# A change to a kernel

A Trainium2 kernel in raw Bass. Each change is traced through the code before it is run; then its result is given, and at the end why.

## The inputs

From the reference program:

~~~python
D_MODEL = 1024
BATCH = 1
SEQ = 256
DEPTH = 4
N_MIXERS = 3
FOX_HEADS = 16
FOX_HEAD_DIM = D_MODEL // FOX_HEADS
Q_BLOCK = 128
S5_GROUP = 16
S5_GROUPS = D_MODEL // S5_GROUP
S5_STATE = 64
SCAN_CHUNK = 128
POOL_WINDOWS = (2, 4, 8, 16)
POOL_GROUP = D_MODEL // len(POOL_WINDOWS)
D_FF = ((8 * D_MODEL + 3 * 256 - 1) // (3 * 256)) * 256
DN_ALPHA = (2.0 * DEPTH) ** 0.25
DN_BETA = (8.0 * DEPTH) ** -0.25
LN_EPS = 1e-5
N_FOX = (DEPTH + 2) // 3
N_S5 = (DEPTH + 1) // 3
N_POOL = DEPTH // 3
kernel_name = "fox_s5_pool_interleaved_deepnorm"
_drawn_inputs = setup_inputs
def setup_inputs(seed: int = 0) -> dict:
    key = jax.random.key(seed)
    ks = jax.random.split(key, 32)
    f32 = jnp.float32
    def nrm(k, shape, sc):
        return jax.random.normal(k, shape, f32) * sc
    d = D_MODEL
    a_im_base = math.pi * jnp.arange(S5_STATE, dtype=f32)
    return {
        "x": nrm(ks[0], (BATCH, SEQ, d), 1.0),
        "ln_g": 1.0 + nrm(ks[1], (DEPTH, 2, d), 0.02),
        "ln_b": nrm(ks[2], (DEPTH, 2, d), 0.02),
        "fox_w_qkv": nrm(ks[3], (N_FOX, d, 3 * d), d ** -0.5),
        "fox_w_f": nrm(ks[4], (N_FOX, d, FOX_HEADS), 0.1 * d ** -0.5),
        "fox_b_f": jax.random.uniform(ks[5], (N_FOX, FOX_HEADS), f32, 1.0, 6.0),
        "fox_w_o": nrm(ks[6], (N_FOX, d, d), DN_BETA * d ** -0.5),
        "s5_w_in": nrm(ks[7], (N_S5, d, d), d ** -0.5),
        "s5_a_re": -0.5 + nrm(ks[8], (N_S5, S5_GROUPS, S5_STATE), 0.01),
        "s5_a_im": a_im_base + nrm(ks[9], (N_S5, S5_GROUPS, S5_STATE), 0.01),
        "s5_log_dt": jax.random.uniform(ks[10], (N_S5, S5_GROUPS), f32, math.log(1e-3), math.log(1e-1)),
        "s5_b_re": nrm(ks[11], (N_S5, S5_GROUPS, S5_STATE, S5_GROUP), (2 * S5_GROUP) ** -0.5),
        "s5_b_im": nrm(ks[12], (N_S5, S5_GROUPS, S5_STATE, S5_GROUP), (2 * S5_GROUP) ** -0.5),
        "s5_c_re": nrm(ks[13], (N_S5, S5_GROUPS, S5_GROUP, S5_STATE), S5_STATE ** -0.5),
        "s5_c_im": nrm(ks[14], (N_S5, S5_GROUPS, S5_GROUP, S5_STATE), S5_STATE ** -0.5),
        "s5_d": nrm(ks[15], (N_S5, d), 1.0),
        "s5_w_glu": nrm(ks[16], (N_S5, d, 2 * d), DN_BETA * d ** -0.5),
        "s5_b_glu": nrm(ks[17], (N_S5, 2 * d), 0.02),
        "pool_w_in": nrm(ks[18], (N_POOL, d, d), d ** -0.5),
        "pool_w_grp": nrm(ks[19], (N_POOL, len(POOL_WINDOWS), POOL_GROUP, POOL_GROUP), POOL_GROUP ** -0.5),
        "pool_scale": 1.0 + nrm(ks[20], (N_POOL, d), 0.02),
        "pool_w_out": nrm(ks[21], (N_POOL, d, d), DN_BETA * d ** -0.5),
        "ffn_w1": nrm(ks[22], (DEPTH, d, D_FF), d ** -0.5),
        "ffn_w3": nrm(ks[23], (DEPTH, d, D_FF), d ** -0.5),
        "ffn_w2": nrm(ks[24], (DEPTH, D_FF, d), DN_BETA * D_FF ** -0.5),
    }
def setup_inputs(seed=0):
    import zlib
    import numpy as np
    out = dict(_drawn_inputs(seed))
    spreads = {}
    factors = {'fox_w_f': 37.087,
     's5_a_re': 64.0,
     's5_a_im': 64.0,
     's5_log_dt': 64.0,
     's5_b_re': 64.0,
     's5_b_im': 64.0,
     's5_c_re': 64.0,
     's5_c_im': 64.0,
     's5_b_glu': 28.294,
     'pool_scale': 76.324}
    for name, (base, spread) in spreads.items():
        noise = np.random.default_rng([zlib.crc32(name.encode()), seed]).standard_normal(out[name].shape)
        drawn = base * np.exp(spread * noise) if base else spread * noise
        out[name] = __import__('jax').numpy.asarray(drawn.astype(out[name].dtype))
    for name, factor in factors.items():
        out[name] = (out[name] * factor).astype(out[name].dtype)
    return out
~~~

## The kernel

This version passes the check below. Parts that the changes do not touch are left out, as marked.

~~~python
from contextlib import ExitStack
import numpy as np
import concourse.bass as bass
from concourse import mybir
F32 = mybir.dt.float32
F32R = mybir.dt.float32r
I32 = mybir.dt.int32
ALU = mybir.AluOpType
ACT = mybir.ActivationFunctionType
AX_X = mybir.AxisListType.X
P = 128
SEQ = 256
D = 1024
KC = D // P
TM = SEQ // P
HALF = 512
DEPTH = 4
D_FF = 2816
FCH = D_FF // P
HEADS, HD = 16, 64
PAIRS = HEADS // 2
GROUPS, GC, ST = 64, 16, 64
# ... lines 23 to 25 left out
ALPHA = (2.0 * DEPTH) ** 0.25
# ... lines 27 to 29 left out
SPL = 3
T_FOX = KC + 2 * PAIRS + KC
T_S5 = KC + 2 * KC
T_POOL = KC + 2 + KC
T_FFN = 3 * FCH
MIXERS = ("fox", "s5", "pool", "fox")
MIX_TILES = {"fox": T_FOX, "s5": T_S5, "pool": T_POOL}
# ... lines 37 to 48 left out
TWO_PI = (6.28125, 0.0019350051879882812, 3.019916e-07)
MAGIC = 12582912.0
# ... lines 51 to 65 left out
def build(nc, t, layers=DEPTH, last_ffn=True):
# ... lines 67 to 72 left out
    n_ln = 2 * layers
    with ExitStack() as ctx:
        def sb(name, shape, dt=F32):
            return ctx.enter_context(nc.sbuf_tensor(name, shape, dt))
        def sem(name):
            return ctx.enter_context(nc.semaphore(name))
        bank = [ctx.enter_context(nc.psum_tensor(f"bank{i}", [P, HALF], F32)) for i in range(8)]
        cst = sb("cst", [P, C_N])
        raw = sb("raw", [P, RAW, D])
        whi = sb("whi", [P, SPL, D], F32R)
        wlo = sb("wlo", [P, SPL, D], F32R)
        x_tm = sb("x_tm", [P, TM, D])
        xhi = sb("xhi", [P, KC, SEQ], F32R)
        xlo = sb("xlo", [P, KC, SEQ], F32R)
        silu = sb("silu", [P, SEQ])
        hval = sb("hval", [P, SEQ])
        hhi = sb("hhi", [P, 2, SEQ], F32R)
        hlo = sb("hlo", [P, 2, SEQ], F32R)
        ln_col = sb("ln_col", [P, 2, 2 * DEPTH, KC])
        stats = sb("stats", [P, TM, 2, 6])
# ... lines 93 to 98 stand in the diff
        bf = sb("bf", [HEADS, 2])
# ... lines 100 to 108 left out
        ohi, olo = overlay(("ohi", [P, KC, SEQ], F32R), ("olo", [P, KC, SEQ], F32R))
        cosT, sinT = overlay(("cosT", [P, GROUPS, NBLK], F32), ("sinT", [P, GROUPS, NBLK], F32))
        sb("held", [P, 2 * KC * SEQ])
        qa, ka, vt, sc, pT, zg, ones = overlay(
            ("qa", [KQ, HEADS, SEQ], F32), ("ka", [KQ, HEADS, SEQ], F32), ("vt", [P, TM, D], F32),
            ("sc", [P, 2, 3 * P], F32), ("pT", [P, 2, 3 * P], F32), ("zg", [HEADS, 4, SEQ], F32), ("ones", [HEADS, SEQ], F32))
# ... lines 115 to 118 left out
        res = slot[0][:, :].rearrange("p (m d) -> p m d", m=TM)
        xval = slot[4][:, :].rearrange("p (b c) -> p b c", b=4)
        gb = slot[2][:, :].rearrange("p (k d) -> p k d", k=2)
        raw_landed = [sem(f"raw_landed{i}") for i in range(RAW)]
        w_hi, w_lo, w_used = sem("w_hi"), sem("w_lo"), sem("w_used")
# ... lines 124 to 131 stand in the diff
        dve_own, act_own, pool_own = sem("dve_own"), sem("act_own"), sem("pool_own")
        stored = sem("stored")
        gate_ps, gate_z, gate_l, ka_rows, qa_rows = sem("gate_ps"), sem("gate_z"), sem("gate_l"), sem("ka_rows"), sem("qa_rows")
        v_sb, q_sb, k_sb = sem("v_sb"), sem("q_sb"), sem("k_sb")
        s_ps, s_sb, e_sb, p_sb = sem("s_ps"), sem("s_sb"), sem("e_sb"), sem("p_sb")
        pT_ps, pT_sb, o_ps, ohi_sb, olo_sb = sem("pT_ps"), sem("pT_sb"), sem("o_ps"), sem("ohi_sb"), sem("olo_sb")
        prm_act, prm_dve = sem("prm_act"), sem("prm_dve")
# ... lines 139 to 146 left out
        glu_ps, sig_sb, glu_sb = sem("glu_ps"), sem("sig_sb"), sem("glu_sb")
# ... lines 148 to 190 left out
        def _(pool):
# ... lines 192 to 199 left out
            def step(ins):
                own[0] += 1
                ins.then_inc(pool_own, 1)
                pool.wait_ge(pool_own, own[0])
# ... lines 204 to 214 left out
                def r(i, n=1):
                    return slot[0][:, i * G:(i + n) * G]
# ... lines 217 to 282 left out
            for l in range(layers):
# ... lines 284 to 293 left out
                for k in range(2):
# ... lines 295 to 298 left out
                    for q in range(2):
                        pool.dma_start(gb[:, q, :], t["ln_row"][q, n].partition_broadcast(P)).then_inc(gb_landed, 16)
                    if n == 1 and layers > 1:
                        s5_tables()
                    pool.wait_ge(gb_landed, 32 * (n + 1))
# ... lines 304 to 310 stand in the diff
        @block.scalar
        def _(act):
            nxt = [0]
            own = [0]
            def step(ins):
                own[0] += 1
                ins.then_inc(act_own, 1)
                act.wait_ge(act_own, own[0])
            def hi(c, k=0):
                act.wait_ge(raw_landed[c % RAW], 16 * (c // RAW + 1) + 16 * k)
                if c >= SPL:
                    act.wait_ge(w_used, c - SPL + 1 + RAW * k)
                nc.scalar.activation(whi[:, c % SPL, :], raw[:, c % RAW, :], ACT.Copy).then_inc(w_hi, 1)
            def hi_to(c):
# ... lines 325 to 340 stand in the diff
                E0 = FCH * l
# ... lines 342 to 357 left out
                act.wait_ge(w_used, T0 + 3 * c)
                nc.scalar.activation(silu[:, :], bank[4][:, 0:SEQ], ACT.Silu).then_inc(silu_ready, 1)
# ... lines 360 to 366 stand in the diff
                act.wait_ge(gate_z, f + 1)
                step(nc.scalar.activation(zg[:, 2, :], zg[:, 1, :], ACT.Exp, scale=-1.0))
# ... lines 369 to 374 stand in the diff
                E1 = PAIRS * f
                E2 = HEADS * f
                for j in range(PAIRS + 2):
# ... lines 378 to 391 left out
                    if 1 <= j <= PAIRS:
                        for s in range(2):
# ... lines 394 to 396 left out
                            nc.scalar.activation(sc[:, s, P:3 * P], sc[:, s, P:3 * P], ACT.Exp, scale=0.125,
                                                 bias=smx[:, s, 3:4], accum_out=smx[:, s, 5:6]).then_inc(e_sb, 1)
# ... lines 399 to 405 stand in the diff
                for c in range(KC):
                    hi_to(T0 + c + 2)
                    act.wait_ge(wb_ps, 2 * c + 1)
                    nc.scalar.copy(BT[:, 8 * c:8 * c + 4, :], bank[4 + (2 * c) % 4][:, :].rearrange("p (g n) -> p g n", g=4)).then_inc(bt_sb, 1)
# ... lines 410 to 447 left out
                for b in range(4):
                    act.wait_ge(yT_ps, b + 1)
# ... lines 450 to 462 stand in the diff
                act.wait_ge(pads_zero, 1)
                for c in range(KC):
                    hi_to(T0 + c + 2)
                    act.wait_ge(w_used, T0 + c + 1)
# ... lines 467 to 474 left out
                for c in range(2):
                    hi_to(T0 + KC + c + 2)
                    for e in range(4):
                        q = 4 * c + e
                        if e < 3:
                            act.wait_ge(pg_ps, 3 * c + e + 1)
# ... lines 481 to 494 stand in the diff
                kind = MIXERS[l]
# ... lines 496 to 498 left out
                elif kind == "s5":
# ... lines 500 to 512 stand in the diff
            own = [0]
            V = nc.vector
            def step(ins):
                own[0] += 1
                ins.then_inc(dve_own, 1)
                dve.wait_ge(dve_own, own[0])
            def lo(c, k=0):
                dve.wait_ge(w_hi, c + 1 + RAW * k)
                V.tensor_tensor(wlo[:, c % SPL, :], raw[:, c % RAW, :], whi[:, c % SPL, :].bitcast(F32), ALU.subtract).then_inc(w_lo, 1)
            def lo_to(c):
# ... lines 523 to 576 stand in the diff
                def gate(c, k=0):
                    dve.wait_ge(silu_ready, E0 + c + 1 + 2 * k)
                    dve.wait_ge(w_used, T0 + 3 * c + (1 if c else 2) + RAW * k)
# ... lines 580 to 595 left out
                chunk(FCH - 2)
# ... lines 597 to 609 stand in the diff
                step(V.memset(ones[:, :], 1.0))
                dve.wait_ge(gate_l, f + 1)
                step(V.scalar_tensor_tensor(zg[:, 1, :], zg[:, 2, :], 8.0, zg[:, 3, :], ALU.mult, ALU.add))
                step(V.tensor_tensor_scan(zg[:, 0, :], ones[:, :], zg[:, 1, :], 0.0, ALU.mult, ALU.add))
# ... lines 614 to 619 stand in the diff
                for j in range(PAIRS + 2):
# ... lines 621 to 643 left out
                            V.tensor_scalar(smx[:, s, 2:4], smx[:, s, 0:2], -0.125, None, ALU.mult).then_inc(s_sb, 1)
# ... lines 645 to 651 stand in the diff
                step(V.tensor_scalar(a, a, MAGIC, None, ALU.subtract))
                step(V.tensor_scalar(a, a, -127.0, 128.0, ALU.max, ALU.min))
                step(V.scalar_tensor_tensor(b, a, -LN2_HI, x, ALU.mult, ALU.add))
                step(V.scalar_tensor_tensor(b, a, -LN2_LO, b, ALU.mult, ALU.add))
                step(V.tensor_scalar(ci.bitcast(I32), a, 127.0, float(1 << 23), ALU.add, ALU.mult))
                step(V.tensor_scalar(y, b, EXP_C[0], None, ALU.mult))
                for cf in EXP_C[1:] + [1.0]:
                    step(V.scalar_tensor_tensor(y, y, cf, b, ALU.add, ALU.mult))
                step(V.tensor_scalar(y, y, 1.0, None, ALU.add))
                step(V.tensor_tensor(y, y, ci, ALU.mult))
            def cmul(yr, yi, ar, ai, br, bi, t1, t2):
                step(V.tensor_tensor(t1, ar, br, ALU.mult))
                step(V.tensor_tensor(t2, ai, bi, ALU.mult))
                step(V.tensor_tensor(yr, t1, t2, ALU.subtract))
# ... lines 666 to 693 stand in the diff
                    lo_to(T0 + c + 2)
                    dve.wait_ge(wb_ps, 2 * c + 2)
                    V.tensor_copy(BT[:, 8 * c + 4:8 * c + 8, :], bank[5 + (2 * c) % 4][:, :].rearrange("p (g n) -> p g n", g=4)).then_inc(bt_sb2, 1)
                dve.wait_ge(x_ready, TM * 2 * l)
# ... lines 698 to 700 left out
                def r(i):
                    return slot[4][:, i * G:(i + 1) * G]
# ... lines 703 to 745 left out
                for j in range(4):
# ... lines 747 to 750 left out
                    V.tensor_tensor(Hs[:, q, 1:NBLK], rot[:, q, 0:NBLK - 1], tmp0[:, q, 0:NBLK - 1], ALU.add).then_inc(hs_sb, 1)
                dve.wait_ge(y_ps, 4)
                step(V.memset(ones_row, 1.0))
                for b in range(4):
# ... lines 755 to 768 stand in the diff
# ... lines 769 to 794 left out
                V.tensor_tensor(olo[:, c - 1, :], slot[3][:, ((c - 1) % 2) * SEQ:((c - 1) % 2 + 1) * SEQ], ohi[:, c - 1, :].bitcast(F32), ALU.subtract).then_inc(plo_sb, 1)
                for c in range(2):
                    lo_to(T0 + KC + c + 2)
                    for e in range(4):
# ... lines 799 to 836 stand in the diff
                    ins = mm(dst, wl, bhi[:, kc, :], start=False, stop=(i == len(chunks) - 1))
                return ins
            def tm(c, a_hi, a_lo, banks, first, last, done=None):
                s = c % SPL
                for m in range(TM):
                    cols = slice(m * P, (m + 1) * P)
                    for j in range(2):
                        mm(banks[2 * m + j][:, :], a_hi[:, cols], whi[:, s, j * HALF:(j + 1) * HALF], start=first, stop=False)
                    for j in range(2):
                        mm(banks[2 * m + j][:, :], a_hi[:, cols], wlo[:, s, j * HALF:(j + 1) * HALF], start=False, stop=False)
                    for j in range(2):
                        ins = mm(banks[2 * m + j][:, :], a_lo[:, cols], whi[:, s, j * HALF:(j + 1) * HALF], start=False, stop=last)
# ... lines 849 to 870 stand in the diff
                acc = bank[0:4]
                def up(c, k=0, first=False):
                    t0 = T0 + (3 * c - 1 if not first else 0)
# ... lines 874 to 893 stand in the diff
                down(0, first=True)
                up(2)
                down(1)
                with pe.Fori(0, (FCH - 4) // 2) as k:
                    up(3, k)
                    down(2, k)
# ... lines 900 to 918 stand in the diff
                        pe.wait_ge(w_lo, tq + 1)
# ... lines 920 to 950 left out
                    if j >= 2:
# ... lines 952 to 954 left out
                        for s in range(2):
# ... lines 956 to 959 left out
                            ins = mm(o[dst, P:SEQ], vt[:, 1, h * HD:(h + 1) * HD], pT[:, s, SEQ:3 * P], start=False, stop=True)
# ... lines 961 to 980 stand in the diff
# ... lines 981 to 1034 left out
                T1 = T0 + KC
# ... lines 1036 to 1042 stand in the diff
                    for c in range(KC):
                        pe.wait_ge(w_lo, T1 + j * KC + c + 1)
                        def done(m, ins):
                            if m == 0:
                                ins.then_inc(glu_ps, 1)
                        ins = tm(T1 + j * KC + c, ohi[:, c, :], olo[:, c, :], banks, False, c == KC - 1, done if c == KC - 1 else None)
# ... lines 1049 to 1060 stand in the diff
                    pe.wait_ge(w_lo, T1 + c + 1)
                    for gl in range(2):
                        gi = 2 * c + gl
                        pe.wait_ge(plo_sb, 2 * gi + 2)
                        for e in range(2):
# ... lines 1066 to 1072 left out
                            else:
# ... lines 1074 to 1083 stand in the diff
            n = 0
# ... lines 1085 to 1101 left out
    def fm(a, c):
        tiles.append(a[:, c * P:(c + 1) * P].reshape(KC, P, P).transpose(1, 0, 2).reshape(P, D))
    def tm(a, kc):
        tiles.append(a[kc * P:(kc + 1) * P, :])
    seen = {"fox": 0, "s5": 0, "pool": 0}
    for l, kind in enumerate(MIXERS):
# ... lines 1108 to 1149 left out
    are, aim, ldt = w["s5_a_re"][0], w["s5_a_im"][0], w["s5_log_dt"][0]
    br, bi = w["s5_b_re"][0], w["s5_b_im"][0]
    cr, ci = (w[k][0].transpose(0, 2, 1) for k in ("s5_c_re", "s5_c_im"))
    ldt = np.broadcast_to(ldt[:, None], are.shape)
# ... lines 1154 to 1181 left out
~~~

## The check

Each version is built for the chip and then run in the instruction-level simulator with its race detector on. The run must end, and the outputs must be finite and agree with the reference within bounds. A version can fail by a data race, a semaphore race, a deadlock, NaN or inf, wrong values, a read of memory that it has not written, or a refusal by the build. The simulator fills memory that was never written with NaN and refuses most reads of bytes that still belong to an earlier tile.

## Change 1, to the kernel above

~~~diff
--- before.py
+++ after.py
@@ -93,6 +93,7 @@
         mv = sb("mv", [P, TM, 2])
         std = sb("std", [P, TM, 1])
         rstd = sb("rstd", [P, TM, 1])
+        nmr = sb("nmr", [P, 1])
         slot = [sb(f"slot{i}", [P, 2 * D]) for i in range(5)]
         smx = sb("smx", [P, 2, 8])
         wf = sb("wf", [P, 2, KC, HEADS])
@@ -124,8 +125,10 @@
         small_landed = sem("small_landed")
         later_landed, x_landed, bglu_landed = sem("later_landed"), sem("x_landed"), sem("bglu_landed")
         sub_done = sem("sub_done")
-        var_ready, std_ready, xn_ready = sem("var_ready"), sem("std_ready"), sem("xn_ready")
-        xnT_ready, xval_ready, xhi_ready, xT_ready = sem("xnT_ready"), sem("xval_ready"), sem("xhi_ready"), sem("xT_ready")
+        var_ready, std_ready, rstd_ready = sem("var_ready"), sem("std_ready"), sem("rstd_ready")
+        xn_ready = [sem("xn0_ready"), sem("xn1_ready")]
+        xval_ready = [sem("xval_dve"), sem("xval_act")]
+        xnT_ready, xhi_ready, xT_ready = sem("xnT_ready"), sem("xhi_ready"), sem("xT_ready")
         gb_landed, x_ready = sem("gb_landed"), sem("x_ready")
         silu_ready = sem("silu_ready")
         h_ready, hhi_ready, hlo_ready = sem("h_ready"), sem("hhi_ready"), sem("hlo_ready")
@@ -304,7 +307,7 @@
                     if n == n_ln - 1:
                         break
                     for m in range(TM):
-                        pool.wait_ge(xn_ready, TM * n + m + 1)
+                        pool.wait_ge(xn_ready[m], n + 1)
                         step(TT(x_tm[:, m, :], res[:, m, :], gb[:, 0, :], ALU.mult))
                         TT(x_tm[:, m, :], x_tm[:, m, :], gb[:, 1, :], ALU.add).then_inc(x_ready, 1)
                     n += 1
@@ -325,16 +328,31 @@
                 while nxt[0] <= min(c, n_tiles - 1):
                     hi(nxt[0])
                     nxt[0] += 1
-            def ln(n, nexttile):
+            def ln(n, ahead):
                 if n >= 0:
                     nc.scalar.preload_act_table(ACT.Sqrt)
                     for m in range(TM):
                         act.wait_ge(var_ready, TM * n + m + 1)
                         nc.scalar.activation(std[:, m, :], mv[:, m, 1:2], ACT.Sqrt, bias=cst[:, C_EPS:C_EPS + 1]).then_inc(std_ready, 1)
+                        if m == 0 and n < n_ln - 1:
+                            act.wait_ge(rstd_ready, n + 1)
+                            nc.scalar.activation(res[:, 0, :], res[:, 0, :], ACT.Identity, scale=rstd[:, 0, :], bias=nmr[:, :]).then_inc(xn_ready[0], 1)
                     if n == n_ln - 1:
                         return
+                hi_to(ahead)
                 for b in range(4):
-                    act.wait_ge(xval_ready, 4 * (n + 1) + b + 1)
+                    if b % 2:
+                        act.wait_ge(xnT_ready, 4 * (n + 1) + b + 1)
+                        for q in range(2):
+                            cols = slice(q * SEQ, (q + 1) * SEQ)
+                            k = 2 * b + q
+                            if n < 0:
+                                ins = nc.scalar.copy(xval[:, b, cols], bank[4 + b][:, cols])
+                            else:
+                                ins = nc.scalar.activation(xval[:, b, cols], bank[4 + b][:, cols], ACT.Identity,
+                                                           scale=ln_col[:, 0, n, k:k + 1], bias=ln_col[:, 1, n, k:k + 1])
+                        ins.then_inc(xval_ready[1], 1)
+                    act.wait_ge(xval_ready[b % 2], 2 * (n + 1) + b // 2 + 1)
                     nc.scalar.activation(xhi[:, 2 * b:2 * b + 2, :], xval[:, b, :].rearrange("p (k t) -> p k t", k=2), ACT.Copy).then_inc(xhi_ready, 1)
             def ffn(l):
                 T0 = starts[l] + MIX_TILES[MIXERS[l]]
@@ -360,7 +378,7 @@
                 act.wait_ge(h_ready, E0 + c + 1)
                 nc.scalar.activation(hhi[:, c % 2, :], hval[:, :], ACT.Copy).then_inc(hhi_ready, 1)
                 nxt[0] = T0 + T_FFN - 1
-                hi_to(T0 + T_FFN + 1)
+                hi_to(T0 + T_FFN)
             def fox(l, f):
                 T0 = starts[l]
                 hi_to(T0 + 2)
@@ -369,6 +387,9 @@
                 nc.scalar.activation(zg[:, 2, :], zg[:, 2, :], ACT.Ln, bias=1.0).then_inc(gate_l, 1)
                 for c in range(KC):
                     hi_to(T0 + c + 2)
+                if l == 0 and layers > 1:
+                    act.wait_ge(prm_dve, 1)
+                    nc.scalar.activation(slot[0][:, 6 * GROUPS:8 * GROUPS], slot[0][:, 4 * GROUPS:6 * GROUPS], ACT.Sin).then_inc(prm_act, 1)
                 for j in range(2):
                     act.wait_ge(w_used, T0 + KC)
                     nc.scalar.copy(vt[:, 0, j * HALF:(j + 1) * HALF], bank[j][:, :]).then_inc(v_sb, 1)
@@ -399,7 +420,7 @@
                     if j >= 2:
                         act.wait_ge(o_ps, E1 + j - 1)
                         nc.scalar.copy(ohi[:, j - 2, :], bank[2 + j % 2][:, 0:SEQ]).then_inc(ohi_sb, 1)
-                for c in range(KC):
+                for c in range(KC - 1):
                     hi_to(T0 + KC + 2 * PAIRS + c + 2)
             def s5(l):
                 T0 = starts[l]
@@ -450,13 +471,13 @@
                     nc.scalar.copy(ohi[:, 2 * b:2 * b + 2, :], bank[4 + b][:, :].rearrange("p (k t) -> p k t", k=2)).then_inc(yhi_sb, 1)
                 for j in range(2):
                     for c in range(KC):
-                        hi_to(T0 + KC + j * KC + c + 2)
+                        hi_to(min(T0 + KC + j * KC + c + 2, T0 + T_S5))
                     for m in range(TM):
                         if m == 0:
                             act.wait_ge(glu_ps, j + 1)
                         else:
                             act.wait_ge(w_used, T0 + KC + (j + 1) * KC)
-                        nc.scalar.activation(slot[1][:, (2 * j + m) * HALF:(2 * j + m + 1) * HALF], bank[4 * j + 2 * m + 1][:, :], ACT.Sigmoid).then_inc(sig_sb, 1)
+                        nc.scalar.activation(slot[1][:, (2 * j + m) * HALF:(2 * j + m + 1) * HALF], bank[4 - 4 * j + 2 * m + 1][:, :], ACT.Sigmoid).then_inc(sig_sb, 1)
             def poolmix(l):
                 T0 = starts[l]
                 act.wait_ge(later_landed, 16 * len(LATER))
@@ -481,14 +502,10 @@
                         else:
                             act.wait_ge(w_used, T0 + KC + c + 1)
                         nc.scalar.activation(xhi[:, q, :], bank[4 + q % 4][:, 0:SEQ], ACT.Copy, scale=pscale[:, q:q + 1]).then_inc(zhi_sb, 1)
-                for c in range(KC):
+                for c in range(KC - 1):
                     hi_to(T0 + KC + 2 + c + 2)
             act.wait_ge(small_landed, 16 * len(FIRST))
-            if layers > 1:
-                act.wait_ge(prm_dve, 1)
-                nc.scalar.activation(slot[0][:, 6 * GROUPS:8 * GROUPS], slot[0][:, 4 * GROUPS:6 * GROUPS], ACT.Sin).then_inc(prm_act, 1)
-            hi_to(1)
-            ln(-1, 0)
+            ln(-1, 2)
             n = 0
             f = 0
             for l in range(layers):
@@ -500,13 +517,15 @@
                     s5(l)
                 else:
                     poolmix(l)
-                ln(n, 0)
+                end = starts[l] + MIX_TILES[kind]
+                ln(n, end + 1)
                 ffn(l)
-                ln(n + 1, 0)
+                ln(n + 1, end + T_FFN + 2)
                 n += 2
-            act.wait_ge(x_ready, 2 * (n_ln - 1) + TM)
-            act.dma_start(t["out"].rearrange("(m p) d -> p m d", m=TM), x_tm[:, :, :]).then_inc(stored, 16)
-            act.wait_ge(stored, 16)
+            for m in range(TM):
+                act.wait_ge(x_ready, TM * (n_ln - 1) + m + 1)
+                act.dma_start(t["out"][m * P:(m + 1) * P, :], x_tm[:, m, :]).then_inc(stored, 16)
+            act.wait_ge(stored, 16 * TM)
         @block.vector
         def _(dve):
             nxt = [0]
@@ -523,54 +542,67 @@
                 while nxt[0] <= min(c, n_tiles - 1):
                     lo(nxt[0])
                     nxt[0] += 1
-            def ln(n, last_tile=None, src=None):
+            def residual(n, m, j, src):
+                if n > 0 and j == 0:
+                    dve.wait_ge(x_ready, TM * (n - 1) + m + 1)
+                cols = slice(j * HALF, (j + 1) * HALF)
+                step(V.scalar_tensor_tensor(res[:, m, cols], x_tm[:, m, cols], ALPHA, src, ALU.mult, ALU.add))
+                return V.bn_stats(stats[:, m, j, :], res[:, m, cols])
+            def mean_rstd(n, m):
+                dve.wait_ge(std_ready, TM * n + m + 1)
+                step(V.reciprocal(rstd[:, m, :], std[:, m, :]))
+            def ln(n, ahead, last_tile=None, glu=None):
                 if n >= 0:
-                    in_psum = src is None
-                    if in_psum:
-                        src = lambda m, j: bank[2 * m + j][:, :]
                     if n == 0 and layers > 1:
                         dve.wait_ge(lam_ready, 1)
                     for m in range(TM):
-                        if n > 0:
-                            dve.wait_ge(x_ready, TM * (n - 1) + m + 1)
-                        if n == 0:
-                            dve.wait_ge(x_landed, 16)
-                        if in_psum and m == 0:
-                            dve.wait_ge(sub_done, n + (1 if n < 2 else 0))
-                        if in_psum and m == 1:
-                            dve.wait_ge(w_used, last_tile + 1)
                         for j in range(2):
-                            cols = slice(j * HALF, (j + 1) * HALF)
-                            step(V.scalar_tensor_tensor(res[:, m, cols], x_tm[:, m, cols], ALPHA, src(m, j), ALU.mult, ALU.add))
-                            ins = V.bn_stats(stats[:, m, j, :], res[:, m, cols])
+                            if glu is None:
+                                b = 2 * m + j
+                                if b < 3:
+                                    dve.wait_ge(sub_done, 3 * (n - (1 if n > 2 else 0)) + b + 1)
+                                else:
+                                    dve.wait_ge(w_used, last_tile + 1)
+                                ins = residual(n, m, j, bank[b][:, :])
+                            elif j == 1:
+                                ins = residual(n, m, j, glu(m, j))
+                            if m == 1 and j == 0 and n < n_ln - 1:
+                                mean_rstd(n, 0)
+                                V.tensor_scalar(nmr[:, :], mv[:, 0, 0:1], rstd[:, 0, :], -1.0, ALU.mult, ALU.mult).then_inc(rstd_ready, 1)
                         step(ins)
                         V.bn_aggr(mv[:, m, :], stats[:, m, :, :]).then_inc(var_ready, 1)
-                    for m in range(TM):
-                        dve.wait_ge(std_ready, TM * n + m + 1)
-                        step(V.reciprocal(rstd[:, m, :], std[:, m, :]))
-                        V.tensor_scalar(res[:, m, :], res[:, m, :], mv[:, m, 0:1], rstd[:, m, :], ALU.subtract, ALU.mult).then_inc(xn_ready, 1)
                     if n == n_ln - 1:
                         dve.wait_ge(gb_landed, 32 * n_ln)
                         for m in range(TM):
-                            dve.wait_ge(xn_ready, TM * n + m + 1)
-                            step(V.tensor_tensor(x_tm[:, m, :], res[:, m, :], gb[:, 0, :], ALU.mult))
-                            V.tensor_tensor(x_tm[:, m, :], x_tm[:, m, :], gb[:, 1, :], ALU.add).then_inc(x_ready, 1)
+                            dve.wait_ge(var_ready, TM * n + m + 1)
+                            step(V.scalar_tensor_tensor(x_tm[:, m, :], res[:, m, :], mv[:, m, 0:1], gb[:, 0, :], ALU.subtract, ALU.mult))
+                            mean_rstd(n, m)
+                            V.scalar_tensor_tensor(x_tm[:, m, :], x_tm[:, m, :], rstd[:, m, :], gb[:, 1, :], ALU.mult, ALU.add).then_inc(x_ready, 1)
                         return
+                    mean_rstd(n, 1)
+                    V.tensor_scalar(res[:, 1, :], res[:, 1, :], mv[:, 1, 0:1], rstd[:, 1, :], ALU.subtract, ALU.mult).then_inc(xn_ready[1], 1)
+                lo_to(ahead)
                 if n == 1 and layers > 1:
                     dve.wait_ge(tables, 1)
-                for b in range(4):
+                def x_lo(b):
+                    dve.wait_ge(xval_ready[b % 2], 2 * (n + 1) + b // 2 + 1)
+                    dve.wait_ge(xhi_ready, 4 * (n + 1) + b + 1)
+                    V.tensor_tensor(xlo[:, 2 * b:2 * b + 2, :], xval[:, b, :].rearrange("p (k t) -> p k t", k=2),
+                                    xhi[:, 2 * b:2 * b + 2, :].bitcast(F32), ALU.subtract).then_inc(xT_ready, 1)
+                for b in (0, 2):
                     dve.wait_ge(xnT_ready, 4 * (n + 1) + b + 1)
                     if n < 0:
-                        V.tensor_copy(xval[:, b, :], bank[4 + b][:, :]).then_inc(xval_ready, 1)
+                        V.tensor_copy(xval[:, b, :], bank[4 + b][:, :]).then_inc(xval_ready[0], 1)
                     else:
                         for q in range(2):
                             cols = slice(q * SEQ, (q + 1) * SEQ)
                             ins = V.tensor_scalar(xval[:, b, cols], bank[4 + b][:, cols], ln_col[:, 0, n, 2 * b + q:2 * b + q + 1],
                                                   ln_col[:, 1, n, 2 * b + q:2 * b + q + 1], ALU.mult, ALU.add)
-                        ins.then_inc(xval_ready, 1)
-                    dve.wait_ge(xhi_ready, 4 * (n + 1) + b + 1)
-                    V.tensor_tensor(xlo[:, 2 * b:2 * b + 2, :], xval[:, b, :].rearrange("p (k t) -> p k t", k=2),
-                                    xhi[:, 2 * b:2 * b + 2, :].bitcast(F32), ALU.subtract).then_inc(xT_ready, 1)
+                        ins.then_inc(xval_ready[0], 1)
+                    if b == 0:
+                        x_lo(0)
+                for b in (1, 2, 3):
+                    x_lo(b)
             def ffn(l):
                 T0 = starts[l] + MIX_TILES[MIXERS[l]]
                 E0 = FCH * l
@@ -597,13 +629,13 @@
                 gate(FCH - 1)
                 gate_lo(FCH - 1)
                 nxt[0] = T0 + T_FFN - 1
-                lo_to(T0 + T_FFN + 1)
+                lo_to(T0 + T_FFN)
             def fox(l, f):
                 T0 = starts[l]
                 E1, E2 = PAIRS * f, HEADS * f
                 lo_to(T0 + 2)
                 dve.wait_ge(gate_ps, f + 1)
-                step(V.tensor_scalar(zg[:, 0, :], bank[7][0:HEADS, 0:SEQ], bf[:, f:f + 1], None, ALU.add))
+                step(V.tensor_scalar(zg[:, 0, :], bank[3][0:HEADS, 0:SEQ], bf[:, f:f + 1], None, ALU.add))
                 step(V.tensor_scalar(zg[:, 3, :], zg[:, 0, :], -1.0, None, ALU.mult))
                 V.tensor_tensor(zg[:, 1, :], zg[:, 0, :], zg[:, 3, :], ALU.max).then_inc(gate_z, 1)
                 step(V.tensor_scalar(zg[:, 3, :], zg[:, 3, :], 0.0, 8.0, ALU.max, ALU.mult))
@@ -614,6 +646,8 @@
                 V.tensor_copy(ka[HD:KQ, :, :], zg[:, 0, :].unsqueeze(1).to_broadcast([HEADS, HEADS, SEQ])).then_inc(ka_rows, 1)
                 for c in range(KC):
                     lo_to(T0 + c + 2)
+                    if l == 0 and layers > 1:
+                        s5_angles(c)
                 dve.wait_ge(w_used, T0 + KC)
                 for j in range(2):
                     V.tensor_copy(vt[:, 1, j * HALF:(j + 1) * HALF], bank[2 + j][:, :]).then_inc(v_sb, 1)
@@ -645,7 +679,7 @@
                     if j >= 2:
                         dve.wait_ge(ohi_sb, E1 + j - 1)
                         V.tensor_tensor(olo[:, j - 2, :], bank[2 + j % 2][:, 0:SEQ], ohi[:, j - 2, :].bitcast(F32), ALU.subtract).then_inc(olo_sb, 1)
-                for c in range(KC):
+                for c in range(KC - 1):
                     lo_to(T0 + KC + 2 * PAIRS + c + 2)
             def vexp(y, x, a, b, ci):
                 step(V.tensor_scalar(a, x, 1.4426950408889634, MAGIC, ALU.mult, ALU.add))
@@ -666,28 +700,34 @@
                 step(V.tensor_tensor(t1, ar, bi, ALU.mult))
                 step(V.tensor_tensor(t2, ai, br, ALU.mult))
                 step(V.tensor_tensor(yi, t1, t2, ALU.add))
-            def s5_angles():
+            def s5_angles(part):
                 def r(i, n=1):
                     return slot[0][:, i * GROUPS:(i + n) * GROUPS]
                 ar, ai, ldt = prm[:, 0, :], prm[:, 1, :], prm[:, 2, :]
                 dt, th, den, t1, mag, t2 = r(0), r(1), r(2), r(3), r(8), r(10)
-                vexp(dt, ldt, t1, t2, r(9))
-                step(V.tensor_tensor(th, ai, dt, ALU.mult))
-                step(V.tensor_tensor(r(11), ar, dt, ALU.mult))
-                vexp(mag, r(11), t1, t2, r(9))
-                step(V.tensor_scalar(t1, th, 1.0 / (2 * np.pi), MAGIC, ALU.mult, ALU.add))
-                step(V.tensor_scalar(t1, t1, MAGIC, None, ALU.subtract))
-                for cpart in TWO_PI:
-                    step(V.scalar_tensor_tensor(th, t1, -cpart, th, ALU.mult, ALU.add))
-                step(V.tensor_scalar(r(4), th, np.pi, -np.pi, ALU.min, ALU.max))
-                step(V.tensor_scalar(t1, r(4), np.pi / 2, -2 * np.pi, ALU.is_gt, ALU.mult))
-                step(V.scalar_tensor_tensor(t2, r(4), np.pi / 2, t1, ALU.add, ALU.add))
-                step(V.tensor_scalar(r(5), t2, np.pi, -np.pi, ALU.min, ALU.max))
-                step(V.tensor_tensor(t1, ar, ar, ALU.mult))
-                step(V.tensor_tensor(t2, ai, ai, ALU.mult))
-                step(V.tensor_tensor(t1, t1, t2, ALU.add))
-                V.reciprocal(den, t1).then_inc(prm_dve, 1)
-            def s5(l):
+                if part == 0:
+                    vexp(dt, ldt, t1, t2, r(9))
+                if part == 1:
+                    step(V.tensor_tensor(th, ai, dt, ALU.mult))
+                    step(V.tensor_tensor(r(11), ar, dt, ALU.mult))
+                if part == 2:
+                    vexp(mag, r(11), t1, t2, r(9))
+                if part == 3:
+                    step(V.tensor_scalar(t1, th, 1.0 / (2 * np.pi), MAGIC, ALU.mult, ALU.add))
+                    step(V.tensor_scalar(t1, t1, MAGIC, None, ALU.subtract))
+                    for cpart in TWO_PI:
+                        step(V.scalar_tensor_tensor(th, t1, -cpart, th, ALU.mult, ALU.add))
+                    step(V.tensor_scalar(r(4), th, np.pi, -np.pi, ALU.min, ALU.max))
+                if part == 4:
+                    step(V.tensor_scalar(t1, r(4), np.pi / 2, -2 * np.pi, ALU.is_gt, ALU.mult))
+                    step(V.scalar_tensor_tensor(t2, r(4), np.pi / 2, t1, ALU.add, ALU.add))
+                    step(V.tensor_scalar(r(5), t2, np.pi, -np.pi, ALU.min, ALU.max))
+                if part == 5:
+                    step(V.tensor_tensor(t1, ar, ar, ALU.mult))
+                    step(V.tensor_tensor(t2, ai, ai, ALU.mult))
+                    step(V.tensor_tensor(t1, t1, t2, ALU.add))
+                    V.reciprocal(den, t1).then_inc(prm_dve, 1)
+            def s5(l, n):
                 T0 = starts[l]
                 G = GROUPS
                 for c in range(KC):
@@ -755,14 +795,18 @@
                     dve.wait_ge(yhi_sb, b + 1)
                     V.tensor_tensor(olo[:, 2 * b:2 * b + 2, :], bank[4 + b][:, :].rearrange("p (k t) -> p k t", k=2),
                                     ohi[:, 2 * b:2 * b + 2, :].bitcast(F32), ALU.subtract).then_inc(ylo_sb, 1)
+                def glu(m, j):
+                    dve.wait_ge(sig_sb, 2 * j + m + 1)
+                    q = slice((2 * j + m) * HALF, (2 * j + m + 1) * HALF)
+                    step(V.tensor_tensor(slot[3][:, q], bank[4 - 4 * j + 2 * m][:, :], slot[1][:, q], ALU.mult))
+                    return slot[3][:, q]
                 for j in range(2):
                     for c in range(KC):
-                        lo_to(T0 + KC + j * KC + c + 2)
+                        lo_to(min(T0 + KC + j * KC + c + 2, T0 + T_S5))
                     for m in range(TM):
-                        dve.wait_ge(sig_sb, 2 * j + m + 1)
-                        q = slice((2 * j + m) * HALF, (2 * j + m + 1) * HALF)
-                        ins = V.tensor_tensor(slot[3][:, q], bank[4 * j + 2 * m][:, :], slot[1][:, q], ALU.mult)
-                        step(ins)
+                        if j == 0:
+                            residual(n, m, 0, glu(m, 0))
+                return glu
             def poolmix(l):
                 T0 = starts[l]
                 V.memset(slot[1][:, 0:6 * 272], 0.0).then_inc(pads_zero, 1)
@@ -799,38 +843,39 @@
                         q = 4 * c + e
                         dve.wait_ge(zhi_sb, q + 1)
                         V.scalar_tensor_tensor(xlo[:, q, :], bank[4 + q % 4][:, 0:SEQ], pscale[:, q:q + 1], xhi[:, q, :].bitcast(F32), ALU.mult, ALU.subtract).then_inc(zlo_sb, 1)
-                for c in range(KC):
+                for c in range(KC - 1):
                     lo_to(T0 + KC + 2 + c + 2)
             dve.wait_ge(small_landed, 16 * len(FIRST))
-            if layers > 1:
-                s5_angles()
-            lo_to(1)
-            ln(-1)
+            ln(-1, 2)
             n = 0
             f = 0
             for l in range(layers):
                 kind = MIXERS[l]
-                src = None
+                glu = None
                 if kind == "fox":
                     fox(l, f)
                     f += 1
                 elif kind == "s5":
-                    s5(l)
-                    src = lambda m, j: slot[3][:, (2 * j + m) * HALF:(2 * j + m + 1) * HALF]
+                    glu = s5(l, n)
                 else:
                     poolmix(l)
-                ln(n, starts[l] + MIX_TILES[kind] - 1, src)
+                end = starts[l] + MIX_TILES[kind]
+                ln(n, end + 1, end - 1, glu)
                 ffn(l)
-                ln(n + 1, starts[l] + MIX_TILES[kind] + T_FFN - 1)
+                ln(n + 1, end + T_FFN + 2, end + T_FFN - 1)
                 n += 2
         @block.tensor
         def _(pe):
             mm = nc.tensor.matmul
-            def fm(c, k, dst, bhi, blo, chunks=None, w_at=None, last=True):
+            def x_split(n, kc):
+                if n is not None and kc % 2 == 0:
+                    pe.wait_ge(xT_ready, 4 * n + kc // 2 + 1)
+            def fm(c, k, dst, bhi, blo, chunks=None, w_at=None, n=None):
                 chunks = list(range(KC)) if chunks is None else chunks
                 w_at = (lambda i: slice(i * P, (i + 1) * P)) if w_at is None else w_at
                 s = c % SPL
                 for i, kc in enumerate(chunks):
+                    x_split(n, kc)
                     wh, wl = whi[:, s, w_at(i)], wlo[:, s, w_at(i)]
                     mm(dst, wh, bhi[:, kc, :], start=(i == 0), stop=False)
                     mm(dst, wh, blo[:, kc, :], start=False, stop=False)
@@ -849,22 +894,33 @@
                     if done is not None:
                         done(m, ins)
                 return ins
+            def tm_end(acts, ready):
+                ready(0)
+                for i, b in ((0, 0), (0, 1), (1, 0), (1, 1), (0, 2), (1, 2), (0, 3), (1, 3)):
+                    if (i, b) == (1, 0):
+                        ready(1)
+                    c, a_hi, a_lo = acts[i]
+                    m, s = b // 2, c % SPL
+                    cols, half = slice(m * P, (m + 1) * P), slice(b % 2 * HALF, (b % 2 + 1) * HALF)
+                    mm(bank[b][:, :], a_hi[:, cols], whi[:, s, half], start=False, stop=False)
+                    mm(bank[b][:, :], a_hi[:, cols], wlo[:, s, half], start=False, stop=False)
+                    ins = mm(bank[b][:, :], a_lo[:, cols], whi[:, s, half], start=False, stop=(i == 1))
+                    if b == 3:
+                        used(ins)
+                    elif i == 1:
+                        ins.then_inc(sub_done, 1)
             def used(ins):
                 ins.then_inc(w_used, 1)
             def lnT(n, src):
-                for b in range(4):
-                    for q in range(2):
-                        for m in range(TM):
-                            if b == 0 and q == 0 and n >= 0:
-                                pe.wait_ge(xn_ready, TM * n + m + 1)
+                for m in range(TM):
+                    if n >= 0:
+                        pe.wait_ge(xn_ready[m], n + 1)
+                    for b in range(4):
+                        for q in range(2):
                             ins = nc.tensor.transpose(bank[4 + b][:, q * SEQ + m * P:q * SEQ + (m + 1) * P],
                                                       src[:, m, (2 * b + q) * P:(2 * b + q + 1) * P], ident)
-                    ins.then_inc(xnT_ready, 1)
-            def sub(n):
-                def done(m, ins):
-                    if m == 0:
-                        ins.then_inc(sub_done, 1)
-                return done
+                        if m == TM - 1:
+                            ins.then_inc(xnT_ready, 1)
             def ffn(l, n):
                 T0 = starts[l] + MIX_TILES[MIXERS[l]]
                 E0 = FCH * l
@@ -874,20 +930,18 @@
                     pe.wait_ge(w_lo, t0 + 1 + RAW * k)
                     if E0 + c >= 1:
                         pe.wait_ge(silu_ready, E0 + c + 2 * k)
-                    if first:
-                        pe.wait_ge(xT_ready, 4 * (n + 1))
-                    ins = fm(t0, k, bank[4][:, 0:SEQ], xhi, xlo)
+                    ins = fm(t0, k, bank[4][:, 0:SEQ], xhi, xlo, n=n if first else None)
                     used(ins)
                     pe.wait_ge(w_lo, t0 + 2 + RAW * k)
                     if E0 + c >= 1:
                         pe.wait_ge(h_ready, E0 + c + 2 * k)
                     ins = fm(t0 + 1, k, bank[5][:, 0:SEQ], xhi, xlo)
                     used(ins)
-                def down(c, k=0, t=None, first=False, last=False):
-                    t = T0 + 3 * c + 4 if t is None else t
+                def down(c, k=0, first=False):
+                    t = T0 + 3 * c + 4
                     pe.wait_ge(w_lo, t + 1 + RAW * k)
                     pe.wait_ge(hlo_ready, E0 + c + 1 + 2 * k)
-                    ins = tm(t, hhi[:, c % 2, :], hlo[:, c % 2, :], acc, first, last, sub(n) if last else None)
+                    ins = tm(t, hhi[:, c % 2, :], hlo[:, c % 2, :], acc, first, False)
                     used(ins)
                 up(0, first=True)
                 up(1)
@@ -900,19 +954,27 @@
                     up(4, k)
                     down(3, k)
                 up(FCH - 1)
-                down(FCH - 2)
-                down(FCH - 1, t=T0 + T_FFN - 1, last=True)
+                t, h = T0 + T_FFN - 2, FCH - 2
+                def ready(i):
+                    pe.wait_ge(w_lo, t + i + 1)
+                    pe.wait_ge(hlo_ready, E0 + h + i + 1)
+                tm_end([(t + i, hhi[:, (h + i) % 2, :], hlo[:, (h + i) % 2, :]) for i in range(2)], ready)
             def fox(l, f, n):
                 T0 = starts[l]
                 E1, E2 = PAIRS * f, HEADS * f
-                pe.wait_ge(xT_ready, 4 * (n + 1) )
                 for kc in range(KC):
-                    ins = mm(bank[7][0:HEADS, 0:SEQ], wf[:, f, kc, :], xval[:, kc // 2, (kc % 2) * SEQ:(kc % 2 + 1) * SEQ], start=(kc == 0), stop=(kc == KC - 1))
+                    b = kc // 2
+                    if kc % 2 == 0:
+                        pe.wait_ge(xval_ready[b % 2], 2 * n + b // 2 + 1)
+                    ins = mm(bank[3][0:HEADS, 0:SEQ], wf[:, f, kc, :], xval[:, kc // 2, (kc % 2) * SEQ:(kc % 2 + 1) * SEQ], start=(kc == 0), stop=(kc == KC - 1))
                 ins.then_inc(gate_ps, 1)
                 for c in range(KC):
                     pe.wait_ge(w_lo, T0 + c + 1)
-                    ins = tm(T0 + c, xhi[:, c, :], xlo[:, c, :], bank[0:4], c == 0, c == KC - 1)
-                    used(ins)
+                    x_split(n, c)
+                    def logits_read(m, ins):
+                        if m == 0:
+                            pe.wait_ge(gate_z, f + 1)
+                    used(tm(T0 + c, xhi[:, c, :], xlo[:, c, :], bank[0:4], c == 0, c == KC - 1, logits_read if c == 0 else None))
                 for j in range(PAIRS + 2):
                     tq = T0 + KC + 2 * j
                     if j < PAIRS:
@@ -961,20 +1023,23 @@
                         ins.then_inc(o_ps, 1)
                 T1 = T0 + KC + 2 * PAIRS
                 pe.wait_ge(olo_sb, E1 + PAIRS)
-                for c in range(KC):
+                for c in range(KC - 2):
                     pe.wait_ge(w_lo, T1 + c + 1)
-                    ins = tm(T1 + c, ohi[:, c, :], olo[:, c, :], bank[0:4], c == 0, c == KC - 1, sub(n) if c == KC - 1 else None)
-                    used(ins)
+                    used(tm(T1 + c, ohi[:, c, :], olo[:, c, :], bank[0:4], c == 0, False))
+                tm_end([(T1 + c, ohi[:, c, :], olo[:, c, :]) for c in (KC - 2, KC - 1)],
+                       lambda i: pe.wait_ge(w_lo, T1 + KC - 2 + i + 1))
             def s5(l, n):
                 T0 = starts[l]
-                pe.wait_ge(xT_ready, 4 * (n + 1))
                 pe.wait_ge(tables, 1)
                 for c in range(KC):
                     pe.wait_ge(w_lo, T0 + c + 1)
+                    x_split(n, c)
                     used(tm(T0 + c, xhi[:, c, :], xlo[:, c, :], bank[0:4], c == 0, c == KC - 1))
                     for i in range(2):
                         if c >= 2:
                             pe.wait_ge((bt_sb, bt_sb2)[i], c - 1)
+                        else:
+                            pe.wait_ge(xval_ready[i], 2 * n + c + 1)
                         for g in range(4):
                             ins = nc.tensor.transpose(bank[4 + (2 * c + i) % 4][:, g * P:(g + 1) * P], BT[:, 8 * c + 4 * i + g, :], ident)
                         ins.then_inc(wb_ps, 1)
@@ -1036,7 +1101,7 @@
                 pe.wait_ge(ylo_sb, 4)
                 pe.wait_ge(bglu_landed, 16)
                 for j in range(2):
-                    banks = bank[4 * j:4 * j + 4]
+                    banks = bank[4 - 4 * j:8 - 4 * j]
                     for m in range(TM):
                         for v in range(2):
                             mm(banks[2 * m + v][:, :], ones_row, bglu[:, v * D + j * HALF:v * D + (j + 1) * HALF], start=True, stop=False)
@@ -1049,12 +1114,11 @@
                         used(ins)
             def poolmix(l, n):
                 T0 = starts[l]
-                pe.wait_ge(xT_ready, 4 * (n + 1))
                 for c in range(KC):
                     pe.wait_ge(w_lo, T0 + c + 1)
                     if c >= 2:
                         pe.wait_ge(pu_sb, c - 1)
-                    ins = fm(T0 + c, 0, bank[c % 2][:, 0:SEQ], xhi, xlo)
+                    ins = fm(T0 + c, 0, bank[c % 2][:, 0:SEQ], xhi, xlo, n=n if c == 0 else None)
                     used(ins)
                 T1 = T0 + KC
                 for c in range(2):
@@ -1074,10 +1138,11 @@
                                 ins.then_inc(pg_ps, 1)
                 T2 = T1 + 2
                 pe.wait_ge(zlo_sb, KC)
-                for c in range(KC):
+                for c in range(KC - 2):
                     pe.wait_ge(w_lo, T2 + c + 1)
-                    ins = tm(T2 + c, xhi[:, c, :], xlo[:, c, :], bank[0:4], c == 0, c == KC - 1, sub(n) if c == KC - 1 else None)
-                    used(ins)
+                    used(tm(T2 + c, xhi[:, c, :], xlo[:, c, :], bank[0:4], c == 0, False))
+                tm_end([(T2 + c, xhi[:, c, :], xlo[:, c, :]) for c in (KC - 2, KC - 1)],
+                       lambda i: pe.wait_ge(w_lo, T2 + KC - 2 + i + 1))
             pe.wait_ge(small_landed, 16 * len(FIRST))
             pe.wait_ge(x_landed, 16)
             lnT(-1, x_tm)
~~~

### Trace

1. Hunks in order.
   - `nmr` [P,1] is added.
   - `xn_ready` and `xval_ready` become pairs and `rstd_ready` is new.
   - Pool waits on `xn_ready[m]`.
   - ACT `ln` normalises `res[:,0]`, evacuates the odd `xval` blocks and calls `hi_to(ahead)`.
   - Look-ahead bounds shrink in `ffn`, `fox`, `s5` and `poolmix`.
   - The Sin moves into fox layer 0, and `s5_angles` is cut into parts between `lo_to` calls.
   - GLU halves swap banks (j=0 on 4-7, j=1 on 0-3).
   - DVE `ln` is split into `residual` and `mean_rstd`.
   - The output goes in two DMAs.
   - PE gains `x_split` and `tm_end`, `lnT` becomes m-outer, and the fox gate moves to bank 3.

2. `tm_end` and `sub_done`. The order is (0,0),(0,1),(1,0),(1,1),(0,2),(1,2),(0,3),(1,3). `sub_done` rises after (1,0), (1,1) and (1,2); `used` fires twice, at b=3. DVE waits `3 * (n - (1 if n > 2 else 0)) + b + 1`. For n=0 this is 1..3, for n=1 4..6. n=2 is s5 and adds none; n=3 gives 7..9, and two earlier normalisations made 6. Bank 3 uses `last_tile + 1`. PE does not touch bank 0 after (1,0), so the DVE read meets no PE write in that bank. Counts agree.

3. FFN tail. FCH=22. `down` covers 0, 1, then 2..19 in nine trips. `tm_end` takes h=20,21 with tiles T0+64, T0+65; the old formula 3*20+4=64 agrees. Could the later release of tile 64 starve ACT? `hi(65)` needs `w_used` T0+63, and `hi(T0+66)` needs T0+64, that is tiles up to 63, used in `up(21)`. Neither needs tile 64, so with the reduced bound `T0 + T_FFN` there is no cycle. `ln` then asks for up to end+T_FFN+2, needing every FFN tile used, which PE does without further help.

4. Mixer tails. Fox: the last trip c=6 reaches T0+KC+2*PAIRS+8, equal to `end`; `hi(end)` needs `w_used` end-2, so the last two tiles are not needed. Poolmix likewise reaches `end`, and s5 is clamped to it. `ln(n, end + 1)` needs end-1 and comes after the statistics. No circular wait.

5. The statistics handshake. DVE: m=0 residuals, `var_ready`, residual (1,0), then `mean_rstd(n, 0)` waits `std_ready` 2n+1. ACT gives that from var m=0 alone, then waits `rstd_ready` n+1, then var m=1. DVE issues the nmr operation before its m=1 aggregate. No cycle. `rstd` is stepped before `nmr`, so the increment covers both. ACT computes res*rstd - mean*rstd, which equals the old formula. For the last n both sides skip this branch.

6. The `tables` guard. DVE waits `tables` at n=1 before writing `xval`; ACT now writes odd blocks with only `xnT_ready` printed. Does ACT overtake s5_tables? ACT's loop begins at b=0 with `xval_ready[0]` >= 2*2+1=5, which DVE raises only after `tables`. The b=1 write comes after it on ACT. Closed by b=0.

7. `xval_ready` loop. ACT: wait [0] for b=0, xhi 0; own evacuation b=1, own [1]; then b=2, b=3. DVE: xval 0, `x_lo(0)` on xhi 1, xval 2, then x_lo 1,2,3. Each wait is met by an earlier item on the other side. Each semaphore has one incrementing engine.

8. PSUM 4-7 after `lnT`. The FFN writes bank 4 after `xT_ready` 4n+1, at which point DVE has read block 0; bank 5 follows all four splits. The s5 transposes write banks 4, 5, 6, 7 after `xval_ready[i]` 2n+c+1: with n=2, values 5 and 6, exactly ln(1)'s. Poolmix writes banks 0 and 1. Closed.

9. Fox gate in bank 3. `tm` c=0 would start bank 3 at m=1; `done` after m=0 waits `gate_z`. The bank read is stepped before the gate_z operation, so it has finished. `DVE lo_to(T0 + 2)` comes before the gate read, so PE's weights are there. Gate operands wait `xval_ready` per block. Earlier bank 3 readers are ordered by xn_ready[1].

10. Start-up parameters. DVE parts 0..5 run in fox trips 0..5; ACT waits `prm_dve` after `hi_to(T0+9)`, which needs only PE tiles and no Sin. Part 3 uses `th` from part 1; t1 and t2 are re-derived in each part before use. `res` shares slot[0], but DVE still waits `lam_ready` before residuals at n=0. The layout of `prm` is left out, so its lifetime across fox rests on unseen lines.

11. GLU. PE waits `ylo_sb` 4, which follows ACT's and DVE's reads of banks 4-7, so j=0 may use them. `glu_ps` covers banks 4,5; ACT reads 5, DVE 4; m=1 reads 7 and 6 after `w_used`. j=1 uses 0-3. `lnT` reuses 4-7 after these reads. `residual(n, m, 0, ...)` now writes slot[0] earlier, while j=1 matmuls read `ohi` and `bglu`; it waits `x_ready` 3 and 4, so Pool has read res. Where `bglu` lives is left out, so an alias with slot[0] cannot be decided here. The `bn_stats` returned there is not stepped, but later stepped DVE operations, on a queue the Trainium skill calls strict FIFO, precede `bn_aggr`.

12. Removed `x_landed` wait on DVE: PE waits it, transposes x, raises `xnT_ready`, and DVE waits that in ln(-1). Ordered transitively.

13. Output and operands. `x_ready` ends at TM*n_ln; waits TM*(n_ln-1)+1, +2; `stored` reaches 32. ACT and DVE read PSUM legally, and per-partition scale and bias are allowed by the skill's ScalarE page. The new buffer is four bytes per partition.

14. Weighing. No printed line leaves a wait short or a bank shared. The riskiest new access is ACT's odd `xval` write at n=1, closed by its b=0 wait; the residue is slot[0] written early beside an unseen `bglu`. The forecast is a pass.

Verdict before the run: it passes the check (chance of passing: 80 in 100).

### Result

The version passed the check.

## Why change 1 passed

A near version deadlocked:

~~~text
DeadlockException: Deadlock detected!
simulate(): machine quiescent with 57 timeline(s) still parked — deadlock:
  core 0 I-159: parked on SemWait { wait: SyncWait { sync_type: semaphore, id: 151, ant_name: Some("prm_act"), wait_mode: sem_ge_imm, wait_value: Some(1), wait_reg: None }, receive_overhead_ns: 35 }
  core 0 I-1752: parked on SemWait { wait: SyncWait { sync_type: semaphore, id: 134, ant_name: Some("gate_ps"), wait_mode: sem_ge_imm, wait_value: Some(1), wait_reg: None }, receive_overhead_ns: 7 }
[cut]
~~~

From that version to this one (the hunks that bear on the fault; 4 others are left out):

~~~diff
--- before.py
+++ after.py
@@ -636,5 +636,5 @@
                 lo_to(T0 + 2)
                 dve.wait_ge(gate_ps, f + 1)
-                step(V.tensor_scalar(zg[:, 0, :], bank[7][0:HEADS, 0:SEQ], bf[:, f:f + 1], None, ALU.add))
+                step(V.tensor_scalar(zg[:, 0, :], bank[3][0:HEADS, 0:SEQ], bf[:, f:f + 1], None, ALU.add))
                 step(V.tensor_scalar(zg[:, 3, :], zg[:, 0, :], -1.0, None, ALU.mult))
                 V.tensor_tensor(zg[:, 1, :], zg[:, 0, :], zg[:, 3, :], ALU.max).then_inc(gate_z, 1)
@@ -870,5 +870,5 @@
             def x_split(n, kc):
                 if n is not None and kc % 2 == 0:
-                    pe.wait_ge(xT_ready, 4 * (n + 1) + kc // 2 + 1)
+                    pe.wait_ge(xT_ready, 4 * n + kc // 2 + 1)
             def fm(c, k, dst, bhi, blo, chunks=None, w_at=None, n=None):
                 chunks = list(range(KC)) if chunks is None else chunks
@@ -966,12 +966,14 @@
                     b = kc // 2
                     if kc % 2 == 0:
-                        pe.wait_ge(xval_ready[b % 2], 2 * (n + 1) + b // 2 + 1)
-                    ins = mm(bank[7][0:HEADS, 0:SEQ], wf[:, f, kc, :], xval[:, kc // 2, (kc % 2) * SEQ:(kc % 2 + 1) * SEQ], start=(kc == 0), stop=(kc == KC - 1))
+                        pe.wait_ge(xval_ready[b % 2], 2 * n + b // 2 + 1)
+                    ins = mm(bank[3][0:HEADS, 0:SEQ], wf[:, f, kc, :], xval[:, kc // 2, (kc % 2) * SEQ:(kc % 2 + 1) * SEQ], start=(kc == 0), stop=(kc == KC - 1))
                 ins.then_inc(gate_ps, 1)
                 for c in range(KC):
                     pe.wait_ge(w_lo, T0 + c + 1)
                     x_split(n, c)
-                    ins = tm(T0 + c, xhi[:, c, :], xlo[:, c, :], bank[0:4], c == 0, c == KC - 1)
-                    used(ins)
+                    def logits_read(m, ins):
+                        if m == 0:
+                            pe.wait_ge(gate_z, f + 1)
+                    used(tm(T0 + c, xhi[:, c, :], xlo[:, c, :], bank[0:4], c == 0, c == KC - 1, logits_read if c == 0 else None))
                 for j in range(PAIRS + 2):
                     tq = T0 + KC + 2 * j
~~~

The easiest break is the base of the PE waits on the counters of `ln`. `ln(-1)` raises `xT_ready` to 4 and each `xval_ready` semaphore to 2. The replaced wait `pe.wait_ge(xT_ready, 4 * (n + 1) )` passed in fox, so the first fox call has n=0 (the call line is left out). The passing `2 * n + b // 2 + 1` asks 1, 1, 2, 2 over the four blocks, and `4 * n + kc // 2 + 1` asks 1 to 4. Both are within reach.

The near version's `2 * (n + 1) + b // 2 + 1` asks 3 at block 0. Only `ln(0)` can give that, and it needs PE's own fox results. PE therefore stops before `ins.then_inc(gate_ps, 1)`. The message shows `gate_ps` parked at 1, DVE's printed wait. DVE then never reaches `s5_angles`, so `prm_dve` and ACT's Sin never come, and the `prm_act` wait parks too, likely Pool's. PE's own park is likely in the cut part. The rule comes from the code: a wait may not ask for a count that only later work of the waiter enables.

The near lines also placed the gate in bank 7; with the base alone mended, its first matmul could write there before block 3 was evacuated. Bank 3 with `pe.wait_ge(gate_z, f + 1)` avoids that overlap; its failure is not run.

On a chip. No chip run of this version is shown, and a pass in the simulator leaves that open.

The trace in hindsight. The forecast was right. Step 8 decided most: it recounts the same base as 4n+1 for the splits and as 5 and 6 for s5 at n=2, matching what `ln(1)` raises. Step 9 covers bank 3, but "Gate operands wait `xval_ready` per block" gives no values. The count the near run failed on, 3 asked against 2 available at n=0 (this version asks 1), was not worked out, so the main deadlock risk was closed only in part. Step 8's "Poolmix writes banks 0 and 1" is too narrow: the poolmix lines on ACT and DVE also read `bank[4 + q % 4]`, so PE writes banks 4 to 7 there too. Those writes come after `plo_sb`, behind a projection that waits for all four splits, so its "Closed" still holds. Step 10 (life of `prm`) and step 11 (place of `bglu`) rested on left-out lines; the pass settles both doubts for the simulator only. PE's n was taken from unseen call lines.

To carry over. When one whole-tensor wait is split into per-block waits, evaluate each new threshold at the first call against the producer's count by then, and check that bank reuse still waits for every block's reader.
